# A change to a kernel

A Trainium2 kernel in Tile. Each change is traced through the code before it is run; then its result is given, and at the end why.

## The inputs

From the reference program:

~~~python
D_MODEL = 1024
BATCH = 1
SEQ = 2048
DEPTH = 1
PLE_DIM = 256
MIX_WIDTH = D_MODEL
HEAD_DIM = 64
ATT_WIDTH = MIX_WIDTH // 2
N_ATT_HEADS = ATT_WIDTH // HEAD_DIM
SG_WIDTH = MIX_WIDTH - ATT_WIDTH
N_SG_GROUPS = 8
SG_GROUP_DIM = SG_WIDTH // N_SG_GROUPS
CHUNK = 128
Q_BLOCK = 128
D_FF = 4 * D_MODEL
IN_PROJ_WIDTH = 3 * ATT_WIDTH + N_ATT_HEADS + 2 * SG_WIDTH
EPS = 1e-6
kernel_name = "hybrid_fox_gmlp_sandwich_ple"
_drawn_inputs = setup_inputs
def setup_inputs(seed: int = 0) -> dict:
    key = jax.random.key(seed)
    ks = jax.random.split(key, 24)
    n = jax.random.normal
    f32 = jnp.float32
    def gain(k, shape):
        return 1.0 + 0.05 * n(k, shape, f32)
    x = n(ks[0], (BATCH, SEQ, D_MODEL), f32)
    p = n(ks[1], (DEPTH, BATCH, SEQ, PLE_DIM), f32)
    w_in = n(ks[2], (DEPTH, D_MODEL, IN_PROJ_WIDTH), f32) * D_MODEL ** -0.5
    f_bias = (jnp.linspace(1.0, 5.0, N_ATT_HEADS, dtype=f32)[None, :]
              + 0.1 * n(ks[3], (DEPTH, N_ATT_HEADS), f32))
    sg_ln_g = gain(ks[4], (DEPTH, SG_WIDTH))
    sg_ln_b = 0.02 * n(ks[5], (DEPTH, SG_WIDTH), f32)
    sg_w = n(ks[6], (DEPTH, N_SG_GROUPS, CHUNK, CHUNK), f32) * CHUNK ** -0.5
    sg_b = 1.0 + 0.02 * n(ks[7], (DEPTH, N_SG_GROUPS, CHUNK), f32)
    att_out_g = gain(ks[8], (DEPTH, ATT_WIDTH))
    sg_out_g = gain(ks[9], (DEPTH, SG_WIDTH))
    w_out = n(ks[10], (DEPTH, MIX_WIDTH, D_MODEL), f32) * MIX_WIDTH ** -0.5
    pre_mix_g = gain(ks[11], (DEPTH, D_MODEL))
    post_mix_g = gain(ks[12], (DEPTH, D_MODEL))
    pre_ffn_g = gain(ks[13], (DEPTH, D_MODEL))
    post_ffn_g = gain(ks[14], (DEPTH, D_MODEL))
    w_ff1 = n(ks[15], (DEPTH, D_MODEL, D_FF), f32) * D_MODEL ** -0.5
    w_ff2 = n(ks[16], (DEPTH, D_FF, D_MODEL), f32) * D_FF ** -0.5
    ple_w = n(ks[17], (DEPTH, PLE_DIM, D_MODEL), f32) * PLE_DIM ** -0.5
    ple_gate_w = n(ks[18], (DEPTH, D_MODEL, D_MODEL), f32) * D_MODEL ** -0.5
    ple_gate_b = 0.02 * n(ks[19], (DEPTH, D_MODEL), f32)
    return {"x": x, "p": p, "w_in": w_in, "f_bias": f_bias,
            "sg_ln_g": sg_ln_g, "sg_ln_b": sg_ln_b, "sg_w": sg_w, "sg_b": sg_b,
            "att_out_g": att_out_g, "sg_out_g": sg_out_g, "w_out": w_out,
            "pre_mix_g": pre_mix_g, "post_mix_g": post_mix_g,
            "pre_ffn_g": pre_ffn_g, "post_ffn_g": post_ffn_g,
            "w_ff1": w_ff1, "w_ff2": w_ff2,
            "ple_w": ple_w, "ple_gate_w": ple_gate_w, "ple_gate_b": ple_gate_b}
def setup_inputs(seed=0):
    import zlib
    import numpy as np
    out = dict(_drawn_inputs(seed))
    spreads = {}
    factors = {'sg_ln_g': 25.573, 'sg_ln_b': 59.997, 'sg_b': 45.445, 'ple_gate_b': 29.08}
    for name, (base, spread) in spreads.items():
        noise = np.random.default_rng([zlib.crc32(name.encode()), seed]).standard_normal(out[name].shape)
        drawn = base * np.exp(spread * noise) if base else spread * noise
        out[name] = __import__('jax').numpy.asarray(drawn.astype(out[name].dtype))
    for name, factor in factors.items():
        out[name] = (out[name] * factor).astype(out[name].dtype)
    return out
~~~

## The kernel

This version passes the check below. Parts that the changes do not touch are left out, as marked.

~~~python
from contextlib import ExitStack
import concourse.bass as bass
import concourse.tile as tile
from concourse import mybir
from concourse.masks import make_identity
from concourse._compat import with_exitstack
F32 = mybir.dt.float32
F32R = mybir.dt.float32r
AF = mybir.ActivationFunctionType
ALU = mybir.AluOpType
AX = mybir.AxisListType
PSUM = bass.MemoryType.PSUM
DRAM = bass.MemoryType.DRAM
P = 128
S = 2048
D = 1024
H = 8
HD = 64
AW = 512
FF = 4096
PLE = 256
NT = S // P
TB = 512
NB = S // TB
KC = D // P
EPS = 1e-6
NEG = -1e30
@with_exitstack
def trunk(ctx, tc, x, p, w_in, f_bias, sg_ln_g, sg_ln_b, sg_w, sg_b, att_out_g, sg_out_g,
# ... lines 30 to 32 left out
    def pool(stack, name, bufs=1, space=None, side="left"):
        kw = {} if space is None else {"space": space}
        return stack.enter_context(tc.tile_pool(name=name, bufs=bufs, side=side, reuse_waits="tile", **kw))
    sc, ve, po, pe, sy = nc.scalar, nc.vector, nc.gpsimd, nc.tensor, nc.sync
# ... lines 37 to 39 left out
    dram = ctx.enter_context(tc.tile_pool(name="dram", bufs=1, space=DRAM))
    qS = dram.tile([H, P + 2, S], F32, name="qS")
    kS = dram.tile([H, P + 2, S], F32, name="kS")
    vS = dram.tile([H, P, NT, P], F32, name="vS")
    ysS = dram.tile([P, NT, 4, 2, P], F32, name="ysS")
    attS = dram.tile([S, AW], F32, name="attS")
    hS = dram.tile([S, D], F32, name="hS")
    yS = dram.tile([S, D], F32, name="yS")
    cS = dram.tile([KC, P, S], F32, name="cS")
    jS = dram.tile([7, 2, P, 2, 512], F32, name="jS")
    hidS = dram.tile([FF // P, P, S], F32, name="hidS")
    const = ctx.enter_context(tc.tile_pool(name="const", bufs=1))
    ident = const.tile([P, P], F32, name="ident")
    make_identity(nc, ident)
    mhalf = const.tile([P, 8], F32, name="mhalf")
    ve.memset(mhalf, -0.5)
    hr_all = const.tile([P, NT], F32, name="hr_all")
    mix_stack = ExitStack()
    const1 = mix_stack.enter_context(tc.tile_pool(name="const1", bufs=1))
    widep = mix_stack.enter_context(tc.tile_pool(name="widep", bufs=1))
    c_all = const1.tile([P, NT, H], F32, name="c_all")
    c0_all = const1.tile([P, NB, H], F32, name="c0_all")
    dmask_r = const1.tile([P, P], F32R, name="dmask")
# ... lines 63 to 66 left out
    ident_r = const1.tile([P, P], F32R, name="ident_r")
    ve.tensor_copy(ident_r, ident)
    def bcast(pool, name, v, n):
        t = pool.tile([P, n], F32, name=name)
        sy.dma_start(t, v[0].partition_broadcast(P))
        return t
    def per_part(pool, name, v, n):
        t = pool.tile([P, n], F32, name=name)
        sy.dma_start(t, v[0].rearrange("(k p) -> p k", p=P))
        return t
    def split(dst, src, hi="pool", lo="dve"):
        if hi == "pool":
            po.tensor_scalar(dst[:, 0], src, 1.0, 0.0, ALU.mult, ALU.add)
        elif hi == "act":
            sc.copy(dst[:, 0], src)
        else:
            ve.tensor_copy(dst[:, 0], src)
        e = {"dve": ve, "pool": po}[lo]
        e.tensor_tensor(dst[:, 1], src, dst[:, 0].bitcast(F32), ALU.subtract)
    def mm3(ps, l, r, first, last):
        pe.matmul(ps, l[0], r[0], start=first, stop=False)
        pe.matmul(ps, l[0], r[1], start=False, stop=False)
        pe.matmul(ps, l[1], r[0], start=False, stop=last)
    def rstd_of(pool, ss, n, width, name="rstd"):
        r = pool.tile([P, n], F32, name=name)
        ve.tensor_scalar(r, ss, 1.0 / width, EPS, ALU.mult, ALU.add)
        po.tensor_tensor(r, r, mhalf[:, :n], ALU.pow)
        return r
    def evac_split(dst, ps, scale, lo_out=None):
        sc.activation(dst[:, 0], ps, AF.Copy, scale=scale)
        ve.scalar_tensor_tensor(dst[:, 1], ps, scale, dst[:, 0].bitcast(F32), ALU.mult, ALU.subtract)
# ... lines 98 to 101 left out
    pM = pool(pmph, "pM", 2, PSUM)
    NKM = 2
    KM = [mst.tile([P, TB], F32R, name=f"KM{e}") for e in range(NKM)]
    QM = [mst.tile([P, TB], F32R, name=f"QM{e}") for e in range(2)]
# ... lines 106 to 109 left out
    def maxima(b):
        bs = slice(b * TB, (b + 1) * TB)
        def rows(h, mh):
            ps = pM.tile([P, 512], F32, name="pM")
            pe.transpose(ps[:8, :P], mh.rearrange("p a b -> p (a b)").bitcast(F32), ident)
            mr = msm.tile([8, P], F32, name="mr", bufs=1)
            sc.copy(mr, ps[:8, :P])
            for l in range(2):
                sy.dma_start(qS[h, P + l, bs].rearrange("(t i) -> t i", i=P), mr[4 * l:4 * l + 4])
        last = None
        ps = pM.tile([P, 512], F32, name="pM")
# ... lines 121 to 123 left out
        for h in range(H):
            q = QM[h % 2]
            sy.dma_start(q[:HD].bitcast(F32), qS[h, :HD, bs])
            mx = msm.tile([P, 4, 6], F32, name="mx")
            po.memset(mx, NEG)
            for c in range(b + 1):
# ... lines 130 to 133 left out
                for tt in range(4):
                    w = TB if c < b else P * (tt + 1)
                    ps = pM.tile([P, 512], F32, name="pM")
# ... lines 137 to 147 left out
            m = msm.tile([P, 4], F32, name="m")
            ve.tensor_reduce(m, mx, AX.X, ALU.max)
            ve.tensor_scalar(m, m, -1.0, c0_all[:, b, h:h + 1], ALU.mult, ALU.subtract)
            mh = msm.tile([P, 2, 4], F32R, name="mh")
# ... lines 152 to 157 left out
    def m_units(b):
        return H * (4 * (b + 1) + 1) + 1
    def put_v(b, tt, ps, st):
        evac_split(st, ps, 1.0)
        for hl in range(2):
            sy.dma_start(vS[:, :, 4 * b + tt, hl * HD:(hl + 1) * HD].rearrange("h p d -> p h d"),
                         st[:, hl].bitcast(F32).rearrange("p (h d) -> p h d", d=HD))
    class Filler:
        def __init__(self, gen, parts, ticks):
            self.gen, self.rate, self.due, self.left = gen, parts / max(1, ticks), 0.0, parts
        def tick(self):
            self.due += self.rate
            while self.due >= 1.0 and self.left:
                self.due -= 1.0
                self.left -= 1
                next(self.gen, None)
        def drain(self):
            for _ in self.gen:
                pass
    wide = [widep.tile([P, 2, 512], F32R, name=f"wide{e}") for e in range(16)]
    with ExitStack() as ph:
# ... lines 179 to 189 left out
        W_HI, W_LO = "act", "pool"
        g_pre = cst.tile([P, KC], F32, name="g_pre")
        g_sgo = cst.tile([P, 4], F32, name="g_sgo")
        fb = cst.tile([P, H], F32, name="fb")
        lng = cst.tile([P, AW], F32, name="lng")
        lnb = cst.tile([P, AW], F32, name="lnb")
        sgb = cst.tile([P, H], F32, name="sgb")
        ones = cst.tile([P, P], F32, name="ones")
        upper = cst.tile([P, P], F32, name="upper")
        sgwT = cst.tile([P, H, 2, P], F32R, name="sgwT")
        csum = cst.tile([P, NB + 1, H], F32, name="csum")
        def prep_consts():
            sy.dma_start(g_pre, pre_mix_g[0].rearrange("(k p) -> p k", p=P))
            sy.dma_start(fb, f_bias[0].partition_broadcast(P))
            sy.dma_start(g_sgo, sg_out_g[0].rearrange("(k p) -> p k", p=P))
            sy.dma_start(lng, sg_ln_g[0].partition_broadcast(P))
            sy.dma_start(lnb, sg_ln_b[0].partition_broadcast(P))
            sy.dma_start(sgb, sg_b[0].rearrange("g t -> t g"))
            ve.memset(csum[:, 0], 0.0)
            ve.memset(ones, 1.0)
            po.affine_select(out=upper, in_=ones, pattern=[[1, P]], compare_op=ALU.is_ge, fill=0.0,
                             base=0, channel_multiplier=-1)
        def prep_sgw():
            for g0 in (0, 4):
                ps = ptp.tile([P, 4, P], F32, name="tp")
                for g in range(4):
                    wn = wk.tile([P, P], F32, name="sgwn")
                    sy.dma_start(wn, sg_w[0, g0 + g])
                    po.affine_select(out=wn, in_=wn, pattern=[[-1, P]], compare_op=ALU.is_ge, fill=0.0,
                                     base=0, channel_multiplier=1)
                    pe.transpose(ps[:, g], wn, ident)
                sc.copy(sgwT[:, g0:g0 + 4, 0], ps)
                ve.tensor_tensor(sgwT[:, g0:g0 + 4, 1], ps, sgwT[:, g0:g0 + 4, 0].bitcast(F32), ALU.subtract)
        def x_load(b):
            st = {"xs": [], "ss": small.tile([P, 4, 2], F32, name="xss")}
            for tt in range(4):
                xt = xin.tile([P, D], F32, name="xt")
                r0 = b * TB + tt * P
                sy.dma_start(xt, x[r0:r0 + P])
                st["xs"].append(xt)
            return st
        def x_norm(st, parts):
            ss = st["ss"]
            for t0, t1 in parts:
                for tt in range(t0, t1):
                    for hf in range(2):
                        junk = sg1.tile([P, 512], F32, name="junk")
# ... lines 237 to 242 left out
                    ve.tensor_scalar(st["xs"][tt], st["xs"][tt], r[:, tt - t0:tt - t0 + 1], None, ALU.mult)
        def x_turn(st, b, kc, aT):
            ps = ptp.tile([P, 4, P], F32, name="tp")
            for tt in range(4):
                pe.transpose(ps[:, tt], st["xs"][tt][:, kc * P:(kc + 1) * P], ident)
            a = wide[b % 2 * KC + kc]
            evac_split(a, ps.rearrange("p a b -> p (a b)"), g_pre[:, kc:kc + 1])
            aT.append(a)
        def wgroup(c0, width, places=None):
            ts = []
            for kc in range(KC):
                raw = wrp.tile([P, 512], F32, name="wraw")
                sy.dma_start(raw[:, :width], w_in[kc * P:(kc + 1) * P, c0:c0 + width])
                t = places[kc] if places else wsp.tile([P, 2, 512], F32R, name="wsp")
                split(t[:, :, :width], raw[:, :width], hi=W_HI, lo=W_LO)
                ts.append(t)
            return ts
        GROUPS = ((2224, 344), (1880, 344), (1536, 344), (0, 512), (512, 512), (1024, 512))
        def block(b, aT, hooks, fill):
            ug = sg1.tile([P, 4, AW], F32, name="ug")
            gv = sg1.tile([P, 4, AW], F32, name="gv")
            s1 = small.tile([P, 4, 2], F32, name="s1")
            ss = small.tile([P, 4], F32, name="lnss")
            mu = small.tile([P, 4], F32, name="mu")
            zf = small.tile([P, 4, H], F32, name="zf")
            vn = sg1.tile([P, 2, 4, AW], F32R, name="vn")
            e = small.tile([P, 4, H], F32, name="lse")
            s_ = small.tile([P, 4, H], F32, name="lss")
            s2 = small.tile([P, 4, H], F32, name="lss2")
            pl = small.tile([P, 4, H], F32, name="lpl")
            car = small.tile([P, 5, H], F32, name="car")
            yss = small.tile([P, 4], F32, name="yss")
            ys = gv
            def v2_done(tt, ps):
                sc.activation(gv[:, tt, 168:], ps[:, :344], AF.Gelu_apprx_tanh, accum_out=s1[:, tt, 0:1])
            def uv_done(tt, ps):
                sc.activation(ug[:, tt, 336:], ps[:, :176], AF.Gelu_apprx_tanh)
                sc.activation(gv[:, tt, :168], ps[:, 176:344], AF.Gelu_apprx_tanh, accum_out=s1[:, tt, 1:2])
                ve.tensor_tensor(mu[:, tt:tt + 1], s1[:, tt, 0:1], s1[:, tt, 1:2], ALU.add)
                ve.tensor_scalar(mu[:, tt:tt + 1], mu[:, tt:tt + 1], -1.0 / AW, None, ALU.mult)
                ve.tensor_scalar(gv[:, tt], gv[:, tt], mu[:, tt:tt + 1], None, ALU.add)
                junk = sg1.tile([P, 512], F32, name="junk")
                sc.activation(junk, gv[:, tt], AF.Square, accum_out=ss[:, tt:tt + 1])
            def fu_done(tt, ps):
                ve.tensor_tensor(zf[:, tt], ps[:, :H], fb, ALU.add)
                sc.activation(ug[:, tt, :336], ps[:, H:344], AF.Gelu_apprx_tanh)
            def qk_done(dst, scale):
                def done(pr, ps):
                    st = stg.tile([P, 2, TB], F32R, name="stg")
                    evac_split(st, ps, scale)
                    for hl in range(2):
                        for o in range(2):
                            r0 = (hl if dst is qS else 1 - hl) * HD
                            sy.dma_start(dst[2 * pr + o, r0:r0 + HD, b * TB:(b + 1) * TB],
                                         st[o * HD:(o + 1) * HD, hl].bitcast(F32))
                return done
            def v_done(tt, ps):
                put_v(b, tt, ps, stg.tile([P, 2, TB], F32R, name="stg"))
# ... lines 301 to 319 left out
            def run_sum():
                ps = pmx.tile([P, 512], F32, name="pmx")
                pe.matmul(ps[:, :32], upper, pl.rearrange("p a h -> p (a h)"), start=True, stop=False)
                pe.matmul(ps[:, :32], ones, car[:, 0:4].rearrange("p a h -> p (a h)"), start=False, stop=True)
                ve.tensor_copy(c_all[:, 4 * b:4 * b + 4].rearrange("p a h -> p (a h)"), ps[:, :32])
            def turn_sum():
                ps = pmx.tile([P, 512], F32, name="pmx")
                for tt in range(4):
                    pe.transpose(ps[:H, tt * P:(tt + 1) * P], c_all[:, 4 * b + tt], ident)
                cT = small.tile([H, 2, TB], F32R, name="cT", bufs=1)
                evac_split(cT, ps[:H], -1.0)
                sy.dma_start(kS[:, P:, b * TB:(b + 1) * TB], cT.bitcast(F32))
            def layer_norm():
                r = rstd_of(small, ss, 4, AW, "lnr")
                for tt in range(4):
                    ve.scalar_tensor_tensor(gv[:, tt], gv[:, tt], r[:, tt:tt + 1], lng, ALU.mult, ALU.mult)
                    ve.tensor_tensor(gv[:, tt], gv[:, tt], lnb, ALU.add)
                    split(vn[:, :, tt], gv[:, tt])
            def mix(g2):
                ps = pmx.tile([P, 512], F32, name="pmx")
                for gg in range(2):
                    g = 2 * g2 + gg
                    gs = slice(g * HD, (g + 1) * HD)
                    o = ps[:, gg * 256:(gg + 1) * 256].rearrange("p (a d) -> p a d", d=HD)
                    mm3(o, (sgwT[:, g, 0], sgwT[:, g, 1]), (vn[:, 0, :, gs], vn[:, 1, :, gs]), True, True)
                    ve.scalar_tensor_tensor(ys[:, :, gs], o, sgb[:, g:g + 1], ug[:, :, gs], ALU.add, ALU.mult)
            def y_norm():
                for tt in range(4):
                    junk = sg1.tile([P, 512], F32, name="junk")
                    sc.activation(junk, ys[:, tt], AF.Square, accum_out=yss[:, tt:tt + 1])
                r = rstd_of(small, yss, 4, AW, "yr")
                for tt in range(4):
                    ve.tensor_scalar(ys[:, tt], ys[:, tt], r[:, tt:tt + 1], None, ALU.mult)
            def y_turn(fc):
                ps = ptp.tile([P, 4, P], F32, name="tp")
                for tt in range(4):
                    pe.transpose(ps[:, tt], ys[:, tt, fc * P:(fc + 1) * P], ident)
                st = stg.tile([P, 2, TB], F32R, name="stg")
                evac_split(st, ps.rearrange("p a b -> p (a b)"), g_sgo[:, fc:fc + 1])
                for hl in range(2):
                    sy.dma_start(ysS[:, 4 * b:4 * b + 4, fc, hl], st[:, hl].bitcast(F32).rearrange("p (t i) -> p t i", i=P))
# ... lines 361 to 368 left out
            for gi, (c0, width) in enumerate(GROUPS):
                if gi == 5 and b == NB - 1:
                    break
                for n in range(4):
                    ps = pacc.tile([P, 512], F32, name="pacc")
# ... lines 374 to 394 left out
        for kc in range(KC):
# ... lines 396 to 419 left out
    yp = pool(ph, "yp")
    wsm = pool(ph, "wsm", 2)
    pT = pool(ph, "pT", 1, PSUM)
    pW = pool(ph, "pW", 1, PSUM)
    acs = pool(aph, "acs", side="right")
    small = pool(aph, "small2", 2, side="right")
    pp = pool(aph, "pp", 5, side="right")
    accp = pool(aph, "accp", 2, side="right")
    pS = pool(aph, "pS", 2, PSUM, side="right")
# ... lines 429 to 431 left out
    KCOLS = 2 * S
    NQ = 3
    KA = acs.tile([P, KCOLS], F32R, name="KA")
    KS = acs.tile([P, KCOLS], F32R, name="KS")
    V = acs.tile([P, KCOLS // P, P], F32R, name="V")
    QB = [acs.tile([P, TB], F32R, name=f"QB{e}") for e in range(NQ)]
    QS = [acs.tile([P, TB], F32R, name=f"QS{e}") for e in range(NQ)]
    w_o = [wide[2 * kc:2 * kc + 2] for kc in range(KC)]
    def pad_q(e):
        po.memset(QB[e][HD:].bitcast(F32), 0.0)
    def pad_k(c):
        cs = slice(c * TB, (c + 1) * TB)
        po.memset(KA[HD:, cs].bitcast(F32), 0.0)
        po.memset(KA[HD:HD + 2, cs].bitcast(F32), 1.0)
# ... lines 446 to 449 left out
    def load_wo(n):
        kc, hs = n // 2, slice(n % 2 * 512, (n % 2 + 1) * 512)
        raw = yp.tile([P, 512], F32, name="xt2", bufs=2)
        sy.dma_start(raw, w_out[kc * P:(kc + 1) * P, hs])
        split(w_o[kc][n % 2], raw)
    blk = {}
    def bias_of(b):
        if b in blk:
            return blk[b]
        n = 4 * (b + 1)
        bias = small.tile([P, NT, H], F32, name="bias", bufs=2)
        ve.scalar_tensor_tensor(bias[:, :n], c_all[:, :n], -1.0,
                                c0_all[:, b].unsqueeze(1).broadcast_to([P, n, H]), ALU.mult, ALU.add)
        blk[b] = bias
        return blk[b]
    heads = [(b, h) for h in range(H) for b in range(2)] + [(b, h) for b in range(2, NB) for h in range(H)]
    def slot(k):
        b, h = heads[k]
        n = TB * (b + 1)
        return h % 4 * 2 * TB if b < 2 else KCOLS - n if b == 2 and h % 2 else (h % (KCOLS // n)) * n
    def qset(k):
        return k % NQ
    def load_kv(k):
        b, h = heads[k]
        n0, n = TB if b == 1 else 0, TB * (b + 1)
        k0, k1 = slot(k) + n0, slot(k) + n
        sy.dma_start(KS[:, k0:k1].bitcast(F32), kS[h, :P, n0:n])
        sy.dma_start(KA[:HD, k0:k1].bitcast(F32), kS[h, HD:P, n0:n])
        sy.dma_start(V[:, k0 // P:k1 // P].bitcast(F32), vS[h, :, n0 // P:n // P])
    def load_q(k):
        b, h = heads[k]
        bs = slice(b * TB, (b + 1) * TB)
        e = qset(k)
        sy.dma_start(QS[e][:HD].bitcast(F32), qS[h, :HD, bs])
        sy.dma_start(QS[e][HD:].bitcast(F32), qS[h, :HD, bs])
        sy.dma_start(QB[e][:HD + 2].bitcast(F32), qS[h, HD:, bs])
    accs, outs = {}, {}
    HI_DVE = ((), (), (), (1, 4, 7, 10))
    SUM_DVE = ((), (), (), (2, 5, 8, 11))
    LO_POOL = ((), (), (), ())
    def scores(k, j):
# ... lines 491 to 493 left out
        off = max(0, j - 4 * b) * P
        js = slice(k0 + j * P, k0 + (j + 1) * P)
        ps = pS.tile([P, 512], F32, name="pS")
        pe.matmul(ps[:, off:], KS[:, js], QS[e][:, off:], start=True, stop=False)
        diag = j >= 4 * b
        by_pe = diag and b < MASKB
        pe.matmul(ps[:, off:], KA[:, js], QB[e][:, off:], start=False, stop=not by_pe)
        if by_pe:
            pe.matmul(ps[:, off:off + P], dmask_r, ident_r, start=False, stop=True)
        if j == 0:
            accs[k] = accp.tile([P, TB], F32, name="acc")
        acc = accs[k]
        pr = acc if j == 0 else pp.tile([P, TB], F32, name="pr")
        sc.activation(pr[:, off:], ps[:, off:], AF.Exp, bias=bias_of(b)[:, j, h:h + 1])
        if diag and not by_pe:
            po.affine_select(out=pr[:, off:off + P], in_=pr[:, off:off + P], pattern=[[1, P]],
                             compare_op=ALU.is_ge, fill=0.0, base=0, channel_multiplier=-1)
        hl = pp.tile([P, 2, TB], F32R, name="hl")
        if j % 12 in HI_DVE[b]:
            ve.tensor_copy(hl[:, 0, off:], pr[:, off:])
        else:
            sc.copy(hl[:, 0, off:], pr[:, off:])
        (po if j % 12 in LO_POOL[b] else ve).tensor_tensor(hl[:, 1, off:], pr[:, off:], hl[:, 0, off:].bitcast(F32),
                                                       ALU.subtract)
# ... lines 518 to 520 left out
    def weigh(k, j, hl):
        b, h = heads[k]
        nj = 4 * (b + 1)
        off = max(0, j - 4 * b) * P
        if j == 0:
            outs[k] = pO.tile([P, 512], F32, name="pO")
        o = outs[k]
        vj = V[:, slot(k) // P + j]
        pe.matmul(o[:, off:], vj, hl[:, 0, off:], start=j == 0, stop=False)
        pe.matmul(o[:, off:], vj, hl[:, 1, off:], start=False, stop=j == nj - 1)
    def finish(k):
        b, h = heads[k]
        os = accp.tile([P, TB], F32, name="os", bufs=1)
        sc.copy(os, outs.pop(k))
        acc = accs.pop(k)
        yield
        lt = pT.tile([P, 4, P], F32, name="pT")
        for tt in range(4):
            pe.transpose(lt[:, tt], acc[:, tt * P:(tt + 1) * P], ident)
        l = small.tile([P, 4], F32, name="l")
# ... lines 541 to 543 left out
        yt = pT.tile([P, 4, P], F32, name="pT")
        for tt in range(4):
            pe.transpose(yt[:, tt], os[:, tt * P:(tt + 1) * P], ident)
        lo = small.tile([P, 4, HD], F32, name="ylo", bufs=1)
        sc.copy(lo, yt[:, :, HD:])
        ve.tensor_tensor(lo, yt[:, :, :HD], lo, ALU.add)
        yo = small.tile([P, 4, HD], F32, name="yo")
# ... lines 551 to 553 left out
    def project(b):
        def load(tt):
            r0 = b * TB + tt * P
            yn = yp.tile([P, AW], F32, name="yn", bufs=2)
            sy.dma_start(yn, attS[r0:r0 + P])
            ss = wsm.tile([P, 1], F32, name="ass")
            junk = yp.tile([P, AW], F32, name="yjunk")
            sc.activation(junk, yn, AF.Square, accum_out=ss)
            r = rstd_of(wsm, ss, 1, AW, "ar")
            ve.scalar_tensor_tensor(yn, yn, r, g_att, ALU.mult, ALU.mult)
            return yn
        yn = load(0)
        yield
        nb = 0
        for tt in range(4):
            r0 = b * TB + tt * P
            ys_t = yp.tile([P, 4, 2, P], F32R, name="ysT")
            sy.dma_start(ys_t.bitcast(F32), ysS[:, r0 // P])
            ps = pT.tile([P, 4, P], F32, name="pT")
            for fc in range(4):
# ... lines 574 to 576 left out
            ya_t = yp.tile([P, 2, 4, P], F32R, name="yaT", bufs=2)
            evac_split(ya_t, ps, 1.0)
            yT = [(ya_t[:, 0, fc], ya_t[:, 1, fc]) for fc in range(4)] + [(ys_t[:, fc, 0], ys_t[:, fc, 1]) for fc in range(4)]
            yield
            ss2 = wsm.tile([P, 2], F32, name="zss")
            hss = wsm.tile([P, 2], F32, name="hss")
            zs, xs = [], []
            for hf in range(2):
                hs = slice(hf * 512, (hf + 1) * 512)
                xt = yp.tile([P, 512], F32, name="xt2", bufs=2)
                sy.dma_start(xt, x[r0:r0 + P, hs])
                xs.append(xt)
                z = yp.tile([P, 512], F32, name="z2", bufs=2)
                zs.append(z)
                if pm_free and nb % 3:
                    ps = pM.tile([P, 512], F32, name="pM")
                else:
                    ps = pW.tile([P, 512], F32, name="pW")
                nb += 1
                for n, kc in enumerate((4, 5, 6, 7, 3, 2, 0, 1)):
                    mm3(ps, yT[kc], (w_o[kc][hf][:, 0], w_o[kc][hf][:, 1]),
                        n == 0, n == KC - 1)
                    yield
                sc.copy(z, ps)
                junk = yp.tile([P, AW], F32, name="yjunk")
                sc.activation(junk, z, AF.Square, accum_out=ss2[:, hf:hf + 1])
            ve.tensor_tensor(ss2[:, 0:1], ss2[:, 0:1], ss2[:, 1:2], ALU.add)
            r = rstd_of(wsm, ss2[:, 0:1], 1, D, "zr")
            for hf in range(2):
                hs = slice(hf * 512, (hf + 1) * 512)
                ve.scalar_tensor_tensor(zs[hf], zs[hf], r, g_post[:, hs], ALU.mult, ALU.mult)
                ve.tensor_tensor(zs[hf], zs[hf], xs[hf], ALU.add)
                sy.dma_start(hS[r0:r0 + P, hs], zs[hf])
                junk = yp.tile([P, AW], F32, name="yjunk")
                sc.activation(junk, zs[hf], AF.Square, accum_out=hss[:, hf:hf + 1])
            ve.tensor_tensor(hss[:, 0:1], hss[:, 0:1], hss[:, 1:2], ALU.add)
            hr = hr_all[:, r0 // P:r0 // P + 1]
            ve.tensor_scalar(hr, hss[:, 0:1], 1.0 / D, EPS, ALU.mult, ALU.add)
            po.tensor_tensor(hr, hr, mhalf[:, :1], ALU.pow)
            yield
    MASKB = 4
    LA = 4
    NPROJ = 1 + 4 * 18
    P2PARTS = 110
    LVSTEPS = 54
# ... lines 622 to 625 left out
    late = None
    pm_free = False
    kv_next = q_next = 0
    def fetch(k):
        nonlocal kv_next, q_next
        while q_next < len(heads) and q_next <= k + NQ - 1:
            load_q(q_next)
            if q_next < 2:
# ... lines 634 to 636 left out
        while kv_next < len(heads):
            b = heads[kv_next][0]
            if kv_next > (k + 6 if b < 2 else k + 1) and not (kv_next == 2 * H and k >= 2 * H - 4):
                break
            load_kv(kv_next)
            kv_next += 1
    class Spread:
        def __init__(self, *gens):
            self.gens, self.due = list(gens), 0.0
        def tick(self, rate):
            self.due += rate
            while self.due >= 1.0 and self.gens:
                if next(self.gens[0], "end") == "end":
                    self.gens.pop(0)
                else:
                    self.due -= 1.0
        def drain(self):
            while self.gens:
                for _ in self.gens.pop(0):
                    pass
    def late_v():
        for tt in range(4):
            ps = pW.tile([P, 512], F32, name="pW")
            ts = slice(tt * P, (tt + 1) * P)
            for kc in range(KC):
                a, w = wide[KC + kc], wide[kc]
                mm3(ps, (a[:, 0, ts], a[:, 1, ts]), (w[:, 0], w[:, 1]), kc == 0, kc == KC - 1)
                yield
            put_v(NB - 1, tt, ps, pp.tile([P, 2, TB], F32R, name="hl"))
            yield
            yield
    lv = Spread(late_v())
    mx3 = Spread(maxima(NB - 1))
    proj = Spread()
    n3 = m_units(NB - 1)
    rates = {0: (M3PART * n3 / 96, 0), 1: (M3PART * n3 / 96, 0), 2: ((1 - M3PART) * n3 / 94, P2PARTS / 96),
             3: (0, (3 * NPROJ - P2PARTS) / 120)}
    ahead = 0
    WO = {i: n for i, n in zip(range(56, 104, 3), (8, 9, 10, 11, 12, 13, 14, 15, 6, 7, 4, 5, 0, 1, 2, 3))}
    for i, (k, j) in enumerate(steps):
        b, h = heads[k]
        if j == 0:
            fetch(k)
        if b == 3 and not pm_free:
            mx3.drain()
            pm_free = True
        mx3.tick(rates[b][0])
        if b < 2:
# ... lines 685 to 691 left out
        if late is not None and (j in (0, 1, 3) if b == 0 else j == 1 or j >= 3):
            bb, hh = heads[late[0]]
            if next(late[1], "end") == "end":
                late = None
                if hh == H - 1:
                    proj.gens.append(project(bb))
        if j == nstep[k] - 1:
            if late is not None:
# ... lines 700 to 702 left out
                if hh == H - 1:
                    proj.gens.append(project(bb))
            late = (k, finish(k))
        proj.tick(rates[b][1])
    for _ in late[1]:
# ... lines 708 to 711 left out
    TF = 1024
    FCH = 256
    TMP = 3
    BSHORT = False
    NF = FF // FCH
    KH = KC // 2
    NBF = S // TF
# ... lines 719 to 727 left out
    pf1 = pool(fps, "pf1", 3, PSUM, side="right")
    g_pf = per_part(fsm, "g_pf", pre_ffn_g, KC)
    v_t = fsm.tile([P, 512], F32, name="v")
    x_t = fsm.tile([P, 512], F32, name="x")
    ws = fsm.tile([P, 2, 2, P], F32, name="ws")
    px = [w1q.tile([P, 4, P], F32, name=f"px{e}") for e in range(3)]
    def w1_places(pl):
        all = pl.tile([P, 3, KC, P], F32, name="w1raw")
        raw = [all[:, e] for e in range(3)]
        wp = [pl.tile([P, 2, 512], F32R, name=f"w1p{e}") for e in range(2)]
        return all, raw, wp, [w[:, e].rearrange("p (h k c) -> p h k c", h=2, k=2) for w in wp for e in range(2)]
    _, w1raw, _, w1p = w1_places(w1q)
    B = [[None] * KH for _ in range(8)]
    for k in range(2):
        for m in range(1, 8):
            B[m][k] = cta.tile([P, 2, 512], F32R, name=f"B{m}_{k}")
    Bn = [row[:] for row in B]
    def halves_of(dst, src, hi, lo):
        if hi == "act":
            sc.copy(dst[:, 0], src)
        else:
            (po if hi == "pool" else ve).tensor_scalar(dst[:, 0], src, 1.0, 0.0, ALU.mult, ALU.add)
        (po if lo == "pool" else ve).tensor_tensor(dst[:, 1], src, dst[:, 0].bitcast(F32), ALU.subtract)
    nps = 0
    pf2 = None
    def new_ps():
        nonlocal nps
        nps += 1
        if pf2 is None or nps % 8 < 3:
            return pf1.tile([P, 512], F32, name="pf1")
        return pf2.tile([P, 512], F32, name="pf2")
    def new_tmp():
        return tmp.tile([P, 512], F32, name="tmp")
    def normed(hx, kc, g):
        t0 = g * 4
        sy.dma_start(hx, hS[t0 * P:(t0 + 4) * P, kc * P:(kc + 1) * P].rearrange("(a p) c -> p a c", p=P))
        po.tensor_tensor(hx, hx, hr_all[:, t0:t0 + 4].unsqueeze(2).broadcast_to([P, 4, P]), ALU.mult)
    def turned(hx):
        ps = new_ps()
        for a in range(4):
            pe.transpose(ps[:, a * P:(a + 1) * P], hx[:, a], ident)
        return ps
    def turn(kc, g, hx):
        normed(hx, kc, g)
        yield
        ps = turned(hx)
        hx = hx.rearrange("p a b -> p (a b)")
        sc.activation(hx, ps, AF.Copy, scale=g_pf[:, kc:kc + 1])
        sy.dma_start(cS[kc, :, g * 512:(g + 1) * 512], hx)
        yield
    def join(k, place, raws):
        for e, (jh, l) in enumerate(((0, 0), (1, 1), (1, 0), (0, 1))):
            sy.dma_start(raws[e], cS[KH * jh + k, :, l * 512:(l + 1) * 512])
        ra, rd, rc, rb = raws
        halves_of(B[2][k], ra, "pool", "dve")
        halves_of(B[5][k], rd, "act", "dve")
        for m, x, y, op, e in ((1, ra, rd, ALU.add, po), (4, rc, ra, ALU.subtract, ve), (3, rb, rd, ALU.subtract, ve),
                               (7, rc, rd, ALU.add, po), (6, ra, rb, ALU.add, po)):
            t = place()
            e.tensor_tensor(t, x, y, op)
            halves_of(B[m][k], t, "act", "dve")
    def join_now(k, b, place, done, ra, rd, h1, h2):
        for n, (hx, dst, jh, l) in enumerate(((h1, ra, 0, 0), (h2, rd, 1, 1), (h1, None, 1, 0), (h2, None, 0, 1))):
            kc = KH * jh + k
            g = g_pf[:, kc:kc + 1]
# ... lines 793 to 795 left out
            if n < 2:
                sc.activation(dst, ps, AF.Copy, scale=g)
                m = 2 + 3 * n
                halves_of(place(m), dst, "pool", "dve")
                done(m)
                if n == 1:
                    t = new_tmp()
                    po.tensor_tensor(t, ra, rd, ALU.add)
                    halves_of(place(1), t, "act", "dve")
                    done(1)
            else:
                for m, r, op in ((4, ra, ALU.subtract), (7, rd, ALU.add)) if n == 2 else ((3, rd, ALU.subtract), (6, ra, ALU.add)):
                    t = new_tmp()
                    ve.scalar_tensor_tensor(t, ps, g, r, ALU.mult, op)
                    halves_of(place(m), t, "act", "dve")
                    done(m)
            yield
    flat = [t.rearrange("p a b -> p (a b)") for t in px]
    def prep_first():
        pa = w1raw[0].rearrange("p k f -> p (k f)")
        pb = w1raw[1].rearrange("p k f -> p (k f)")
        v4, x4 = (t.rearrange("p (a b) -> p a b", b=P) for t in (v_t, x_t))
        n = 0
        for k in range(2):
            now = join_now(k, 0, lambda m: B[m][k], lambda m: None, pa[:, :512], pa[:, 512:], v4, x4)
            for g in range(2):
                for kc in (2 + k, 6 + k):
# ... lines 823 to 826 left out
    def prep_next():
        for k in (3, 2, 1, 0):
            def place(m):
                return Bn[m][k % 2 if Bn[m][1] is not None else 0]
            def done(m):
                if k > 1:
                    sy.dma_start(jS[m - 1, k - 2], place(m).bitcast(F32))
            yield from join_now(k, 1, place, done, flat[0], flat[1], px[2], px[2])
    pfill = Filler(prep_first(), 16, NPROJ - 10)
    for n, _ in enumerate(project(NB - 1)):
        pfill.tick()
    pfill.drain()
    ph.close()
    pmph.close()
    mix_stack.close()
    fl = ExitStack()
    ctb = pool(fl, "ctb")
    jts = ExitStack()
    jt = pool(jts, "jt")
    pf2 = pool(fps, "pf2", 5, PSUM)
    for k in range(2, KH):
        for m in range(1, 8):
            B[m][k] = Bn[m][k] = ctb.tile([P, 2, 512], F32R, name=f"B{m}_{k}")
    def A(c, j):
        return c, slice(KH * j, KH * (j + 1))
    terms = ((2, A(1, 0), A(1, 1), ALU.add), (5, A(0, 0), A(0, 1), ALU.add), (1, A(0, 0), A(1, 1), ALU.add),
             (4, A(1, 1), None, None), (3, A(0, 0), None, None),
             (7, A(0, 1), A(1, 1), ALU.subtract), (6, A(1, 0), A(0, 0), ALU.subtract))
    NU = NBF * NF
    run = []
    for u in range(NU):
        if u % NF == 0:
            run += [(u, n, q) for q in range(2) for n in range(7)]
        else:
            run += [(u, n, q) for n in range(7) for q in range(2)]
    raws, nraw, nleft = {}, 0, 0
    lefts = {}
    def load_w1(u, c):
        nonlocal nraw
        t = w1raw[nraw % 3]
        nraw += 1
        f0 = u % NF * FCH + c * P
        sy.dma_start(t, w_ff1[:, f0:f0 + P].rearrange("(k p) f -> p k f", p=P))
        raws[u, c] = t
    def left(i):
        nonlocal nleft
        u, n, q = run[i]
        for c in (1, 0):
            if (u, c) not in raws:
                load_w1(u, c)
        if i % 14 == 0 and u + 1 < NU:
            load_w1(u + 1, 1)
        _, x, y, op = terms[n]
        x, y = (z and raws[u, z[0]][:, z[1]][:, 2 * q:2 * q + 2] for z in (x, y))
        w = w1p[nleft % 4]
        nleft += 1
# ... lines 883 to 887 left out
        lefts[i] = w
        if i % 14 == 13 and u + 1 < NU:
            load_w1(u + 1, 0)
    def square(u, c, th, src):
        r = new_tmp()
        if isinstance(src, tuple):
            ve.tensor_tensor(r, src[0], src[1], ALU.add)
            src = r
        sc.activation(r, src, AF.Relu)
        sc.activation(r, r, AF.Square)
        t0 = u // NF * TF + th * 512
        sy.dma_start(hidS[u % NF * 2 + c, :, t0:t0 + 512], r)
    pss = {}
    def ff1(i, Bk):
        u, n, q = run[i]
        m = terms[n][0]
        if q == 0:
            pss[m] = new_ps()
        ps = pss[m]
        w = lefts.pop(i)
        for k in (2 * q, 2 * q + 1):
            b = Bk[m][k]
            mm3(ps, (w[:, 0, k % 2], w[:, 1, k % 2]), (b[:, 0], b[:, 1]), k == 0, k == KH - 1)
        if q == 0:
            return
        if m == 2:
            sc.copy(x_t, ps)
        elif m == 5:
            ve.tensor_tensor(v_t, ps, x_t, ALU.add)
# ... lines 917 to 922 left out
        elif m == 3:
            t = new_tmp()
            sc.copy(t, ps)
            f = pss[5]
            ve.tensor_tensor(f, f, t, ALU.add)
            square(u, 0, 1, f)
# ... lines 929 to 931 left out
        else:
            square(u, 1, 1, (ps, v_t))
    for k in range(2, KH):
        pl = [jt.tile([P, 512], F32, name=f"j{k}_{e}") for e in range(9)]
        free = pl[4:]
        join(k, lambda: free.pop(0), pl[:4])
    jts.close()
    ctc = pool(fl, "ctc")
    for k in range(2):
        for m in range(1, 8):
            Bn[m][k] = None if BSHORT and (m, k) == (6, 1) else ctc.tile([P, 2, 512], F32R, name=f"C{m}_{k}")
    NU2 = FF // 1024
    order = (5, 3, 1, 6, 7, 4, 2)
    lterm = {1: ("A00", "A11", ALU.add), 2: ("A10", "A11", ALU.add), 3: ("A00",), 4: ("A11",), 5: ("A00", "A01", ALU.add),
             6: ("A10", "A00", ALU.subtract), 7: ("A01", "A11", ALU.subtract)}
    rterm = {1: ("B00", "B11", ALU.add), 2: ("B00",), 3: ("B01", "B11", ALU.subtract), 4: ("B10", "B00", ALU.subtract),
             5: ("B11",), 6: ("B00", "B01", ALU.add), 7: ("B10", "B11", ALU.add)}
    after = {6: ("A00", "B01"), 7: ("A01", "B11"), 4: ("B10",), 2: ("A11", "B00", "A10")}
    steps2 = [(b, u, m, k) for b in range(NBF) for u in range(NU2) for m in order for k in range(4)]
    raw2, LT, RT, ops2 = {}, [], [], {}
    def load_raw(name, b, u):
        i, j = int(name[1]), int(name[2])
        if name[0] == "A":
            t0 = b * TF + i * 512
            c0 = 8 * u + 4 * j
            sy.dma_start(raw2[name], hidS[c0:c0 + 4, :, t0:t0 + 512].rearrange("c p t -> p c t"))
        else:
            r0 = u * 1024 + i * 512
            sy.dma_start(raw2[name], w_ff2[r0:r0 + 512, j * 512:(j + 1) * 512].rearrange("(c p) d -> p c d", p=P))
    sums = [x_t, v_t, ws.rearrange("p a k c -> p (a k c)")]
    nsum = 0
    SUMS = (lambda m, k, l: m in (1, 6, 7) and k == (1 if l else 3), lambda m, k, l: m in (1, 6, 7) and k == (1 if l else 3))
    def combos(i):
        nonlocal nsum
        b, u, m, k = steps2[i]
        lr = []
        for ring, term in ((LT, lterm[m]), (RT, rterm[m])):
# ... lines 969 to 976 left out
            halves_of(dst, src, "act", "dve")
            lr.append(dst)
        ops2[i] = lr
        if k == 3 and (b, u) != (NBF - 1, NU2 - 1):
            for name in after.get(m, ()):
                load_raw(name, *((b, u + 1) if u + 1 < NU2 else (b + 1, 0)))
    def ff2_done(b, u, m, ps):
        am = acc[m]
        for tt in range(4):
            if u == 0:
                sc.copy(am[tt], ps[tt])
            else:
                ve.tensor_tensor(am[tt], ps[tt], am[tt], ALU.add)
        if u < NU2 - 1:
            return
        def comb(d, s, op, e, tt):
            e.tensor_tensor(acc[d][tt], acc[d][tt], acc[s][tt], op)
        for tt in range(4):
            if m == 6:
                def f(tt=tt):
                    comb(6, 1, ALU.add, ve, tt)
                    comb(1, 5, ALU.subtract, po, tt)
                    comb(6, 3, ALU.add, po, tt)
                    comb(3, 5, ALU.add, ve, tt)
            elif m == 7:
                def f(tt=tt):
                    comb(7, 1, ALU.add, po, tt)
            elif m == 4:
                def f(tt=tt):
                    comb(7, 4, ALU.add, ve, tt)
            elif m == 2:
                def f(tt=tt):
                    comb(4, 2, ALU.add, po, tt)
                    comb(6, 2, ALU.subtract, ve, tt)
                    post(b, 1, tt, acc[4][tt], acc[6][tt])
            else:
                break
            tail.append(f)
        if m == 2:
            tail[-4:-4] = [lambda tt=tt: post(b, 0, tt, acc[7][tt], acc[3][tt]) for tt in range(4)]
    def post(b, th, tt, lo, hi):
        r0 = b * TF + th * 512 + tt * P
        ss = small.tile([P, 2], F32, name="fss")
        for hf, a in enumerate((lo, hi)):
            sc.activation(acc[1][tt], a, AF.Square, accum_out=ss[:, hf:hf + 1])
        ve.tensor_tensor(ss[:, 0:1], ss[:, 0:1], ss[:, 1:2], ALU.add)
        r = rstd_of(small, ss[:, 0:1], 1, D, "fr")
        for hf, a in enumerate((lo, hi)):
            hs = slice(hf * 512, (hf + 1) * 512)
            ve.scalar_tensor_tensor(a, a, r, g_qf[:, hs], ALU.mult, ALU.mult)
            sy.dma_start(yS[r0:r0 + P, hs], a)
    nl = 0
    fill = Filler(prep_next(), 32, 13 * 14)
    for i, (u, n, q) in enumerate(run):
# ... lines 1031 to 1037 left out
        if i == (NF + 2) * 14:
# ... lines 1039 to 1044 left out
            for name in ("A00", "A01", "B11"):
                raw2[name] = lrp.tile([P, 4, 512], F32, name=name)
            w1all, w1raw, w1x, w1p = w1_places(w1q)
            LT += [lrq.tile([P, 2, 512], F32R, name=f"L{e}") for e in range(4)]
            RT += [lrq.tile([P, 2, 512], F32R, name=f"R{e}") for e in range(4)]
# ... lines 1050 to 1063 left out
    accp = pool(fl, "accp3")
# ... lines 1065 to 1070 left out
    acc = {m: [accp.tile([P, 512], F32, name=f"acc{m}_{tt}") for tt in range(4)] for m in order}
    LT += [w1x[0], lrx.tile([P, 2, 512], F32R, name="L5")]
    RT += [w1x[1], lrx.tile([P, 2, 512], F32R, name="R5")]
    for name in ("B01", "A11", "B00", "A10", "B10"):
        if name == "B01":
            raw2[name] = w1all.rearrange("p a k f -> p (a k f)")[:, :2048].rearrange("p (k d) -> p k d", k=4)
        else:
            raw2[name] = (rwb if name == "B10" else rwa).tile([P, 4, 512], F32, name=name)
        load_raw(name, 0, 0)
    wple = [[gcs.tile([P, 2, 512], F32R, name=f"wp{hf}{kc}") for kc in range(2)] for hf in range(2)]
    sums += [gcs.tile([P, 512], F32, name="sum")]
    pTs = gcs.tile([P, 2, 2, 2, P], F32R, name="pT4")
# ... lines 1083 to 1087 left out
    def load_wide(dst, src):
        nonlocal nst
        raw = stage[nst % 4] if nst >= 4 else new_tmp()
        nst += 1
        sy.dma_start(raw, src)
        halves_of(dst, raw, "act" if nst % 2 else "pool", "dve")
    def load_h(t):
        ht = raw2[("A00", "A01")[t // 2 % 2]][:, t % 2 * 2:t % 2 * 2 + 2].rearrange("p a b -> p (a b)")
        sy.dma_start(ht, hS[t * P:(t + 1) * P])
        for hf in range(2):
            hs = slice(hf * 512, (hf + 1) * 512)
            y = new_tmp()
            sy.dma_start(y, yS[t * P:(t + 1) * P, hs])
            ve.tensor_tensor(ht[:, hs], ht[:, hs], y, ALU.add)
        hts[t] = ht
    def turn_p(t):
        pt = acc[5][0][:, t % 2 * PLE:(t % 2 + 1) * PLE]
        sy.dma_start(pt, p[t * P:(t + 1) * P])
        ps = new_ps().rearrange("p (a b) -> p a b", b=P)
        for kc in range(2):
            pe.transpose(ps[:, kc], pt[:, kc * P:(kc + 1) * P], ident)
        evac_split(pTs[:, t % 2], ps[:, :2], 1.0)
    def turn_h(t):
        for g in range(2):
            ps = new_ps().rearrange("p (a b) -> p a b", b=P)
            for kk in range(4):
                kc = 4 * g + kk
                pe.transpose(ps[:, kk], hts[t][:, kc * P:(kc + 1) * P], ident)
            evac_split(hT[2 * (t % 2) + g].rearrange("p h (k c) -> p h k c", k=4), ps, 1.0)
    def gate(t):
        pT = pTs[:, t % 2]
        for hf in range(2):
# ... lines 1120 to 1137 left out
    def wg_in(dsts):
        for dst in dsts:
            n = len(wgt[0]) + len(wgt[1])
            hf, kc = n // KC, n % KC
            load_wide(dst, ple_gate_w[kc * P:(kc + 1) * P, hf * 512:(hf + 1) * 512])
            wgt[hf].append(dst)
# ... lines 1144 to 1146 left out
    for i, (b, u, m, k) in enumerate(steps2):
# ... lines 1148 to 1159 left out
        L, R = ops2.pop(i)
        for tt in range(4):
# ... lines 1162 to 1170 left out
        if i == last - 5:
            rws.close()
            hTp = pool(fr, "hTp", side="right")
            hT += [hTp.tile([P, 2, 512], F32R, name=f"hT{e}") for e in range(2)]
            rws2.close()
            wgp = pool(fr, "wgp", side="right")
            wg_in([wgp.tile([P, 2, 512], F32R, name=f"wg{e}") for e in range(6)])
# ... lines 1178 to 1191 left out
        for _ in range(2):
# ... lines 1193 to 1196 left out
_INS = ["x", "p", "w_in", "f_bias", "sg_ln_g", "sg_ln_b", "sg_w", "sg_b", "att_out_g", "sg_out_g",
        "w_out", "pre_mix_g", "post_mix_g", "pre_ffn_g", "post_ffn_g", "w_ff1", "w_ff2",
        "ple_w", "ple_gate_w", "ple_gate_b"]
def kernel(**inputs):
# ... lines 1201 to 1205 left out
    for name in _INS:
        a = _np.ascontiguousarray(inputs[name])
        arrays[f"in_{name}_dram"] = a
        args.append(nc.dram_tensor(f"in_{name}_dram", a.shape, mybir.dt.from_np(a.dtype), kind="ExternalInput").ap())
    args.append(nc.dram_tensor("out_0_dram", (1, S, D), F32, kind="ExternalOutput").ap())
# ... lines 1211 to 1215 left out
~~~

## The check

Each version is built for the chip and then run in the instruction-level simulator with its race detector on. The run must end, and the outputs must be finite and agree with the reference within bounds. A version can fail by a data race, a semaphore race, a deadlock, NaN or inf, wrong values, a read of memory that it has not written, or a refusal by the build. The simulator fills memory that was never written with NaN and refuses most reads of bytes that still belong to an earlier tile. Tile gives a tile its slot at its first write; tiles of one tag take their slots in the order in which the code first writes them, while other ready work may be reordered; a deadlock over slots is found when the kernel is built. The race detector takes semaphore waits and drains, with what follows from them, as order. Queue order serves between TensorE's matmuls and transposes, except in the row-tile case below; on another engine it does not order a compute instruction's write after an earlier compute instruction's read, whatever the distance. It also counts as data races, when nothing orders them, two engines on one PSUM bank and 32-partition quadrant, reads included; two matmuls from different row tiles of one tiling mode into one bank and quadrant; and two Pool instructions in which different Q7 cores both read or both write the same 16 partitions, the cores being counted from each operand's start partition. A wait on an engine's compute instruction covers its earlier compute instructions. Most reads of SBUF or PSUM bytes last written under another tensor's name are refused, padding included.

## Change 1, to the kernel above

~~~diff
--- before.py
+++ after.py
@@ -564,7 +564,7 @@
             return yn
         yn = load(0)
         yield
-        nb = 0
+        nb = 2 * (b == NB - 1)
         for tt in range(4):
             r0 = b * TB + tt * P
             ys_t = yp.tile([P, 4, 2, P], F32R, name="ysT")
@@ -580,26 +580,30 @@
             yield
             ss2 = wsm.tile([P, 2], F32, name="zss")
             hss = wsm.tile([P, 2], F32, name="hss")
-            zs, xs = [], []
-            for hf in range(2):
-                hs = slice(hf * 512, (hf + 1) * 512)
+            zs, xs, pss = [], [], []
+            def begin(hf):
+                nonlocal nb
                 xt = yp.tile([P, 512], F32, name="xt2", bufs=2)
-                sy.dma_start(xt, x[r0:r0 + P, hs])
+                sy.dma_start(xt, x[r0:r0 + P, hf * 512:(hf + 1) * 512])
                 xs.append(xt)
-                z = yp.tile([P, 512], F32, name="z2", bufs=2)
-                zs.append(z)
-                if pm_free and nb % 3:
-                    ps = pM.tile([P, 512], F32, name="pM")
-                else:
-                    ps = pW.tile([P, 512], F32, name="pW")
+                zs.append(yp.tile([P, 512], F32, name="z2", bufs=2))
+                ps = (pM if pm_free and nb % 3 else pW).tile([P, 512], F32, name="pM" if pm_free and nb % 3 else "pW")
+                pss.append(ps)
                 nb += 1
-                for n, kc in enumerate((4, 5, 6, 7, 3, 2, 0, 1)):
-                    mm3(ps, yT[kc], (w_o[kc][hf][:, 0], w_o[kc][hf][:, 1]),
-                        n == 0, n == KC - 1)
+            if b == NB - 1 and tt == 0:
+                parts = ((0, (4, 5, 6, 7)), (1, (4, 5, 6, 7)), (0, (3, 2, 0, 1)), (1, (3, 2, 0, 1)))
+            else:
+                parts = ((0, (4, 5, 6, 7, 3, 2, 0, 1)), (1, (4, 5, 6, 7, 3, 2, 0, 1)))
+            for hf, kcs in parts:
+                if kcs[0] == 4:
+                    begin(hf)
+                for kc in kcs:
+                    mm3(pss[hf], yT[kc], (w_o[kc][hf][:, 0], w_o[kc][hf][:, 1]), kc == 4, kc == 1)
                     yield
-                sc.copy(z, ps)
-                junk = yp.tile([P, AW], F32, name="yjunk")
-                sc.activation(junk, z, AF.Square, accum_out=ss2[:, hf:hf + 1])
+                if kcs[-1] == 1:
+                    sc.copy(zs[hf], pss[hf])
+                    junk = yp.tile([P, AW], F32, name="yjunk")
+                    sc.activation(junk, zs[hf], AF.Square, accum_out=ss2[:, hf:hf + 1])
             ve.tensor_tensor(ss2[:, 0:1], ss2[:, 0:1], ss2[:, 1:2], ALU.add)
             r = rstd_of(wsm, ss2[:, 0:1], 1, D, "zr")
             for hf in range(2):
@@ -775,9 +779,10 @@
         sc.activation(hx, ps, AF.Copy, scale=g_pf[:, kc:kc + 1])
         sy.dma_start(cS[kc, :, g * 512:(g + 1) * 512], hx)
         yield
-    def join(k, place, raws):
+    def join_load(k, raws):
         for e, (jh, l) in enumerate(((0, 0), (1, 1), (1, 0), (0, 1))):
             sy.dma_start(raws[e], cS[KH * jh + k, :, l * 512:(l + 1) * 512])
+    def join(k, place, raws):
         ra, rd, rc, rb = raws
         halves_of(B[2][k], ra, "pool", "dve")
         halves_of(B[5][k], rd, "act", "dve")
@@ -836,6 +841,8 @@
     for n, _ in enumerate(project(NB - 1)):
         pfill.tick()
     pfill.drain()
+    jraw = [flat[e] for e in range(3)] + [w1raw[2].rearrange("p k f -> p (k f)")[:, :512]]
+    join_load(2, jraw)
     ph.close()
     pmph.close()
     mix_stack.close()
@@ -932,9 +939,11 @@
         else:
             square(u, 1, 1, (ps, v_t))
     for k in range(2, KH):
-        pl = [jt.tile([P, 512], F32, name=f"j{k}_{e}") for e in range(9)]
-        free = pl[4:]
-        join(k, lambda: free.pop(0), pl[:4])
+        pl = [jt.tile([P, 512], F32, name=f"j{k}_{e}") for e in range(9 if k == 3 else 5)]
+        if k == 3:
+            jraw = pl[5:]
+            join_load(k, jraw)
+        join(k, lambda: pl.pop(0), jraw)
     jts.close()
     ctc = pool(fl, "ctc")
     for k in range(2):
~~~

### Trace

1. Hunks in order.
   - `nb = 2 * (b == NB - 1)`: changes which PSUM pool `project` picks (tags "pM", "pW").
   - `begin(hf)`: moves the "xt2" load and the "z2" and PSUM tile creation into a helper. `parts` interleaves two accumulation groups when b=3, tt=0. Evacuation moves under `kcs[-1] == 1`.
   - `join_load`: splits the four `cS` loads from `join`.
   - After `pfill.drain()`: `jraw` is built from `flat[0..2]` and 512 columns of `w1raw[2]`, and `join_load(2, jraw)` is issued before `ph.close()`.
   - Join loop: the `jt` tiles become 5 for k=2 and 9 for k=3. k=3 takes `pl[5:]` as raws.

2. Python scoping of `begin`. Is `nonlocal nb` legal, and does any captured name change underneath it? `nb` is assigned in `project`, so `nonlocal` binds to it. `r0`, `xs`, `zs` and `pss` are locals of `project`, and `begin` is redefined after the lists in each tt. The later trunk-level `pss = {}` is a different variable, because `project` assigns its own. `x` remains the kernel argument. The second loop, `for hf in range(2): hs = ...`, defines its own `hs`, so losing the first `hs` costs nothing.

3. PSUM choice for b=3. `pm_free` was set when the first b=3 step arrived.
   - tt=0: nb=2 gives 2%3=2, so pM; nb=3 gives 0, so pW.
   - tt=1: nb=4 and 5, both pM.
   - tt=2: nb=6 is pW, nb=7 is pM.
   - tt=3: nb=8 is pM, nb=9 is pW.

   Do the two open groups share a bank? No: one tile is from pM and the other from pW, which are separate pools, and each is a full [P, 512] F32 bank. The Trainium skill's PSUM page states that a first matmul clears written-bits only in its own 2 KiB bank. The start of group 1 therefore leaves the bits of group 0 set.

4. Flags and order in tt=0. `parts` runs hf0 over 4,5,6,7, hf1 over 4,5,6,7, hf0 over 3,2,0,1, then hf1 over 3,2,0,1.
   - `begin` fires only where `kcs[0] == 4`, so once per hf. `pss[0]` and `pss[1]` exist before each use.
   - `kc == 4` gives start on the first `mm3` only, and `kc == 1` gives stop on the last only.
   - The tuple ending in 7 does not evacuate; the one ending in 1 does.

   Each hf still sums eight kc values in the order 4,5,6,7,3,2,0,1, so the arithmetic is the same. For the other tt and for b<3 the single tuple gives `kc == 4` at n=0 and `kc == 1` at n=7, as before. The accumulation closes cleanly.

5. Slots while both halves are open. Could this cycle?
   - "xt2" has two slots. xs[0] and xs[1] are first written in order and are live together at the final adds in both versions. Earlier holders (`load_wo`, the previous project) end on reads that do not depend on tt=0.
   - "z2" has two slots, first written by `sc.copy(zs[0])`, then `sc.copy(zs[1])`, in code order.
   - pW has one slot. hf1 takes it after its previous user's evacuation, and tt=0 asks for it once. The next pW request is at tt=2, after the `sc.copy` of tt=0, hf1.
   - pM has two slots. tt=0 uses one and tt=1 uses two; the second of tt=1 waits for the copy of hf0 in tt=0, which depends on no tt=1 write.

   "yjunk" is requested in the old order. No cycle forms.

6. Yield count. Per tt: one after `yT`, then 4 times 4 or 2 times 8 equals 16, then one at the end, so 18. NPROJ = 1 + 4*18 still agrees, so `pfill` keeps its 73 ticks. Lines 574 to 576 are untouched.

7. Early load of `cS`. Which rows does `join_load(2, ...)` read, and are they written? With KH=4 it reads kc = 2 and 6, l = 0 and 1. `prep_first` takes `for kc in (2 + k, 6 + k)` for g in 0,1, so k=0 covers kc 2 and 6 and k=1 covers 3 and 7. The call that consumes them is in lines 823 to 826, left out. `turn` is the printed writer, `cS[kc, :, g * 512:(g + 1) * 512]`, and `pfill.drain()` traces all of it before `join_load`. DMA order on one queue is not completion order. `cS` is a tile of a `dram` pool whose reads are tracked against writes, so the load gets a completion wait.

8. Destination buffers. Is each whole, alive and correctly shaped? `px[e]` is [P, 4, P], so `flat[e]` is [P, 512]. `w1raw[2]` is [P, 8, P], flattened to 1024 and cut to 512. Both come from `w1q` rather than `ph`, `pmph` or `mix_stack`; `prep_next` later still uses `flat`, and `load_w1` still uses `w1raw`, so they outlive the three closes. Bytes and names match: the DMA writes all 512 columns under the px and w1raw names, and `join` reads the same views. Nothing is read unwritten.

9. Overwrites around the early load. Before: `prep_first` may hold px as `turn` buffers, whose last act is the DMA from `hx` to `cS`. `join_load` is traced after it on the same tile, so the write waits for that read. After: between `join_load(2)` and `join(2)` the printed lines close and open pools, define functions and lists, and make tiles; `load_w1` and `left` are defined but not called. The first load into `w1raw[2]` is nraw=2, from `left(0)`'s `load_w1(u + 1, 1)` in the later run loop, and it waits for the readers of rb. `prep_next` writes `flat` later still. Can that wait circle back? `join(2)` needs only `jraw`, `jt` and `ctb`, none of which depends on the run loop.

10. Inside `join`. `place()` is called five times, for m = 1, 4, 3, 7, 6. For k=2, `pl` has 5 tiles, all popped. For k=3, `jraw = pl[5:]` is a new list of the last four tiles, and `pl.pop(0)` removes the first five. The raws stay distinct from the temporaries. Order ra, rd, rc, rb matches the `enumerate` pairs (0,0), (1,1), (1,0), (0,1). `B[2][2]` and `B[5][2]` were assigned in the preceding loop. Pool operands are all in SBUF, start at partition 0 and have equal shapes.

11. Space. `jt` held 18 tiles of 2 KiB and now holds 14, so it shrinks by 8 KiB. No other pool grows. `ctc` takes the space after `jts.close()`, and its waits follow the tiles that previously held those bytes.

12. Weighing. Forecast: the version passes. The riskiest new access is the DMA into px and `w1raw[2]` ahead of the pool closes. It is closed by `pfill.drain()` before it and by the absence of any `load_w1` or `prep_next` call before `join(2)`. The interleaved groups close on pM against pW, by `nb = 2`. Remaining doubt lies in omitted lines of `prep_first` and in scheduling of slots.

Verdict before the run: it passes the check (chance of passing: 92 in 100).

### Result

The version passed the check.

## Why change 1 passed

A near version deadlocked:

~~~text
DeadlockException: Deadlock detected!
Tile xt2_8153 (needed by I-8154, InstDMACopy from kernel.py::453) is waiting for a slot of tag 'xt2' (without tag= or offset=, a tile's tag is its name) of pool 'yp' (bufs=2); all of that tag's slots are held by xt2_8074, xt2_8078.
Tile ysT_8822 (needed by I-8823, InstDMACopy from kernel.py::571) is waiting for a slot of tag 'ysT' (without tag= or offset=, a tile's tag is its name) of pool 'yp' (bufs=1); all of that tag's slots are held by ysT_8441.
[cut]
~~~

From that version to this one:

~~~diff
--- before.py
+++ after.py
@@ -582,5 +582,6 @@
             hss = wsm.tile([P, 2], F32, name="hss")
             zs, xs, pss = [], [], []
-            for hf in range(2):
+            def begin(hf):
+                nonlocal nb
                 xt = yp.tile([P, 512], F32, name="xt2", bufs=2)
                 sy.dma_start(xt, x[r0:r0 + P, hf * 512:(hf + 1) * 512])
@@ -591,8 +592,10 @@
                 nb += 1
             if b == NB - 1 and tt == 0:
-                order = ((0, (4, 5, 6, 7)), (1, (4, 5, 6, 7)), (0, (3, 2, 0, 1)), (1, (3, 2, 0, 1)))
+                parts = ((0, (4, 5, 6, 7)), (1, (4, 5, 6, 7)), (0, (3, 2, 0, 1)), (1, (3, 2, 0, 1)))
             else:
-                order = ((0, (4, 5, 6, 7, 3, 2, 0, 1)), (1, (4, 5, 6, 7, 3, 2, 0, 1)))
-            for hf, kcs in order:
+                parts = ((0, (4, 5, 6, 7, 3, 2, 0, 1)), (1, (4, 5, 6, 7, 3, 2, 0, 1)))
+            for hf, kcs in parts:
+                if kcs[0] == 4:
+                    begin(hf)
                 for kc in kcs:
                     mm3(pss[hf], yT[kc], (w_o[kc][hf][:, 0], w_o[kc][hf][:, 1]), kc == 4, kc == 1)
~~~

The delicate place is the two-slot tag "xt2", which `project` shares with `load_wo`. `WO` runs over `range(56, 104, 3)`. Blocks 0 and 1 take 96 steps, so n=2 and n=3, both kc=1, come at steps 98 and 101. `project(0)` is then already being ticked, at rate 110/96.

By step 101 at most six `next` calls have run, which is at most four of hf0's eight `mm3`. `if kcs[0] == 4: begin(hf)` opens hf1 only on the eleventh. So hf0 holds one slot and `load_wo` has the other.

The near version ran the `xt2` loads of both halves in `for hf in range(2)` before any `mm3`. Its message shows the `load_wo` DMA (`kernel.py::453`) waiting for "xt2", with xt2_8074 and xt2_8078 holding both slots, likely xs[0] and xs[1]. They are freed by the final adds, which need the kc=1 products, which need the `w_o` tiles that `load_wo` fills. ysT_8822 waits for ysT_8441; both are numbered after the `load_wo` tile, so they belong to later tt, stuck behind that.

The rule comes from the check's text and the message: a slot is taken at first write, in code order within a tag. In this version hf1's slot is requested before hf0's group has closed only for `b == NB - 1` and `tt == 0`, after the last `load_wo`.

On a chip. No chip run of this version is shown, and a pass in the simulator leaves that open.

The trace in hindsight. The forecast was right. Step 5 came nearest to deciding it, but covered the "xt2" slots only for block 3, where it places `load_wo` among "Earlier holders". It did not test `project(0)`, during which kc=1 is still being loaded, so the risk shown by the near version stayed unexamined. Steps 3 and 4 hold on recount: nb 2 to 9 gives pM, pW, pM, pM, pW, pM, pM, pW, and each half sums eight kc. Steps 6, 10 and 11 also hold: 73 yields, five `place()` calls, 18 tiles down to 14. Step 7 rested on left-out lines of `prep_first`, step 8 on the ones before `pf1`, and step 9 on those of `prep_first`. The pass settles both doubts of step 12 for the simulator.

To carry over. When tile first writes move earlier in a generator, list every other user of that tag traced between its yields. Check that a load the generator's own matmuls need can still get a slot, in the first block as well as in the block the change targets.
